# A change to a kernel

A Trainium2 kernel in Tile. Each change is traced through the code before it is run; then its result is given, and at the end why.

## The inputs

From the reference program:

~~~python
D_MODEL = 1024
BATCH = 1
SEQ = 256
DEPTH = 4
CTX_LEN = 256
GRID_W = 64
N_MIXERS = 3
N_HEADS = 16
HEAD_DIM = D_MODEL // N_HEADS
ATTN_SCALE = HEAD_DIM ** -0.5
WIN_ROWS_MAX = 8
WIN_COLS = 16
RPB_ROWS = 2 * WIN_ROWS_MAX - 1
RPB_COLS = 2 * WIN_COLS - 1
CONF_KERNEL = 31
SHORT_KERNEL = 3
D_FF = 4 * D_MODEL
N_MOD = 6
EPS = 1e-6
N_NA = (DEPTH + 2) // 3
N_CONF = (DEPTH + 1) // 3
N_SC = DEPTH // 3
kernel_name = "hybrid_na_conformer_shortconv_dit"
_first_inputs = setup_inputs
_narrow_inputs = setup_inputs
~~~

The reference program's inputs, by name, type and shape:

~~~text
x: float32 [1, 256, 1024]
c: float32 [1, 1024]
ctx: float32 [1, 256, 1024]
c_ctx: float32 [1024]
mod_w: float32 [4, 1024, 6144]
mod_b: float32 [4, 6144]
norm1_g: float32 [4, 1024]
norm2_g: float32 [4, 1024]
mlp_w1: float32 [4, 1024, 4096]
mlp_w2: float32 [4, 4096, 1024]
na_wqkv: float32 [2, 1024, 3072]
na_wo: float32 [2, 1024, 1024]
na_rpb: float32 [2, 16, 15, 31]
cv_w1: float32 [1, 1024, 2048]
cv_b1: float32 [1, 2048]
cv_dw: float32 [1, 31, 1024]
cv_dwb: float32 [1, 1024]
cv_ln_g: float32 [1, 1024]
cv_ln_b: float32 [1, 1024]
cv_w2: float32 [1, 1024, 1024]
cv_b2: float32 [1, 1024]
sc_win: float32 [1, 1024, 3072]
sc_conv: float32 [1, 3, 1024]
sc_wout: float32 [1, 1024, 1024]
final_g: float32 [1024]
~~~

## The kernel

This version passes the check below. Parts that the changes do not touch are left out, as marked.

~~~python
from contextlib import ExitStack
import concourse.bass as bass
import concourse.tile as tile
from concourse import mybir
from concourse.masks import make_identity
from concourse._compat import with_exitstack
F32 = mybir.dt.float32
F32R = mybir.dt.float32r
I32 = mybir.dt.int32
BF16 = mybir.dt.bfloat16
AF = mybir.ActivationFunctionType
ALU = mybir.AluOpType
AX = mybir.AxisListType
P = 128
D = 1024
KT = D // P
LAT = 256
CTXN = 256
NTOK = LAT + CTXN
DEPTH = 4
HEADS = 16
EPS = 1e-6
CONF_K = 31
CONF_PAD = 15
PITCH = 288
DELAY = 4
NU = 0
NW = 8
BIASB = 2
MODRATE = 0.6
VECTOR_TILES = (0, 1, 3)
VECTOR_RATE = 4
NEG = -1e30
class Net:
    def __init__(self, ctx, tc, t):
        self.tc, self.nc, self.t = tc, tc.nc, t
        pool = lambda name, bufs, **kw: ctx.enter_context(tc.tile_pool(name=name, bufs=bufs, **kw))
        self.const = pool("const", 1)
        self.res = pool("res", 1)
        self.work = pool("work", 1)
        self.dram = pool("dram", 1, space=bass.MemoryType.DRAM)
        self.psum = pool("psum", 1, space=bass.MemoryType.PSUM)
        self.n = 0
        self.mods = {}
        self.gs = {}
        self.back, self.rate, self.credit = [], 0.0, 0.0
    def name(self, s):
        self.n += 1
        return f"{s}_{self.n}"
    def tmp(self, shape=(P, NTOK), dtype=F32):
        return self.work.tile(list(shape), dtype, tag="t", bufs=7, name=self.name("t"))
    def small(self, cols=4):
        return self.work.tile([P, cols], F32, tag="small", bufs=24, name=self.name("s"))
    def hid(self, dtype=F32):
        return self.work.tile([P, NTOK], dtype, tag="h", bufs=22, name=self.name("h"))
    def act(self, k, part):
        return self.work.tile([P, NTOK], F32R, tag=f"a{part}{k}", name=self.name("a"))
    def ps(self, tag="mm"):
        bufs = {"mm": 6, "x": 2}[tag]
        return self.psum.tile([P, 512], F32, tag=tag, bufs=bufs, name=self.name(tag))
    def raw(self, shape):
        return self.work.tile([P] + list(shape), F32, tag="raw", bufs=4, name=self.name("raw"))
    def wtile(self, shape, dtype=F32R):
        return self.work.tile([P] + list(shape), dtype, tag="w", bufs=10, name=self.name("w"))
    def weights(self, w, k0, nk, segs, low=None):
        nc = self.nc
        wide = sum(n for _, n in segs)
        h = 1024 // wide
        parts = []
        for r0 in range(k0, k0 + P * nk, P * h):
            raw, hi, lo = self.raw([h, wide]), self.wtile([h, wide]), self.wtile([h, wide])
            o = 0
            for c0, n in segs:
                nc.sync.dma_start(out=raw[:, :, o:o + n],
                                  in_=w[r0:r0 + P * h, c0:c0 + n].rearrange("(k p) c -> p k c", p=P))
                o += n
            nc.scalar.activation(out=hi, in_=raw, func=AF.Copy)
            (low or nc.vector).tensor_tensor(out=lo, in0=raw, in1=hi.bitcast(F32), op=ALU.subtract)
            parts += [(hi[:, j], lo[:, j]) for j in range(h)]
        return parts
    def mm3(self, out, a, b, start, stop):
        mm = self.nc.tensor.matmul
        mm(out=out, lhsT=a[0], rhs=b[0], start=start, stop=False)
        mm(out=out, lhsT=a[0], rhs=b[1], start=False, stop=False)
        mm(out=out, lhsT=a[1], rhs=b[0], start=False, stop=stop)
    def gemm(self, w, segs, acts, cols, evac, k0=0, nk=KT, tall=False, first=False, low=None):
        outs = range(sum(n for _, n in segs) // P)
        each = cols if isinstance(cols, list) else [cols] * len(outs)
        each = [slice(*c) for c in each]
        pss = {}
        def step(d, k, part):
            if d not in pss:
                pss[d] = self.ps()
            s, c = slice(d * P, d * P + P), each[d]
            self.mm3(pss[d][:, c], (part[0][:, s], part[1][:, s]), (acts[k][0][:, c], acts[k][1][:, c]),
                     k == 0, k == nk - 1)
        block = 8 if tall else 4
        for b0 in range(0, nk, block):
            parts = self.weights(w, k0 + P * b0, block, segs, low)
            last = b0 + block == nk
            if first:
                for kk in range(block):
                    for d in outs:
                        step(d, b0 + kk, parts[kk])
                        if last and kk == block - 1:
                            evac(d, pss[d][:, each[d]], each[d])
                    self.tick()
                    yield
            else:
                for d in outs:
                    for kk in range(block):
                        step(d, b0 + kk, parts[kk])
                        if tall and kk == 3:
                            self.tick()
                            yield
                    if last:
                        evac(d, pss[d][:, each[d]], each[d])
                    self.tick()
                    yield
    def gemm_turns(self, chunks, acts, evac, nk=KT, first=False, between=None):
        for turn in range(2):
            c = slice(turn * LAT, turn * LAT + LAT)
            pss = {}
            def step(d, k, kk, parts, d0):
                if d // 2 not in pss:
                    pss[d // 2] = self.ps()
                out = pss[d // 2][:, (d % 2) * LAT:(d % 2) * LAT + LAT]
                s = slice((d - d0) * P, (d - d0) * P + P)
                self.mm3(out, (parts[kk][0][:, s], parts[kk][1][:, s]), (acts[k][0][:, c], acts[k][1][:, c]),
                         k == 0 and d % 2 == 0, k == nk - 1 and d % 2 == 1)
            def done(d):
                for e in (d - 1, d):
                    evac(e, pss[d // 2][:, (e % 2) * LAT:(e % 2) * LAT + LAT], c)
# ... lines 134 to 150 left out
            if turn == 0 and between is not None:
                between()
    def chunk_pair(self, w, segs, k0=0, low=None):
        return [(self.weights(w, k0 + 512 * i, 4, segs, low), 4 * i, 0) for i in range(2)]
    def run_all(self, *gens):
        for g in gens:
            for _ in g:
                pass
    @staticmethod
    def interleave(main, side, n_side, n_main):
        done = 0
        for i, _ in enumerate(main):
            while done * n_main < (i + 1) * n_side:
                next(side, None)
                done += 1
    def split(self, src, hi, lo, low=None):
        self.nc.scalar.activation(out=hi, in_=src, func=AF.Copy)
        (low or self.nc.vector).tensor_tensor(out=lo, in0=src, in1=hi.bitcast(F32), op=ALU.subtract)
    def tick(self):
        self.credit += self.rate
        while self.credit >= 1.0:
            self.credit -= 1.0
            self.back_step()
    def back_step(self):
        if self.back and next(self.back[0], 0) == 0:
            self.back.pop(0)
    def background(self, gen, rate):
        self.back.append(gen)
        self.rate = rate
    def finish_back(self, left=0):
        while len(self.back) > left:
            self.back_step()
        if not self.back:
            self.rate = self.credit = 0.0
    def mod_tile(self, layer):
        if layer not in self.mods:
            self.mods[layer] = self.res.tile([P, 6, 2, KT], F32, tag=f"mod{layer}", name=self.name("mod"))
            self.gs[layer] = self.res.tile([P, 2, 2, KT], F32, tag=f"gs{layer}", name=self.name("gs"))
        return self.mods[layer]
    def mod_rows(self, ps):
        nc = self.nc
        m = self.tmp([P, LAT])
        nc.scalar.copy(out=m, in_=ps[:, :LAT])
        tp = self.ps("x")
        for b in range(2):
            nc.tensor.transpose(out=tp[:, b * P:(b + 1) * P], in_=m[:, b * P:(b + 1) * P], identity=self.ident)
        return tp[:, :LAT].rearrange("p (b g c) -> p b g c", b=2, g=4)
    def mod_store(self, layer, m, s, j, src):
        nc = self.nc
        n = 2 * src.shape[2]
        c = slice(j, j + n)
        v = self.mod_tile(layer)[:, m, s, c]
        b = self.par("mod_b", layer * 48 + m * KT + j, n)
        two = lambda ap: ap.rearrange("p (h b) -> p h b", h=2)
        nc.vector.tensor_tensor(out=two(v), in0=src, in1=two(b), op=ALU.add)
        if m in (1, 4):
            g = self.par("norm1_g" if m == 1 else "norm2_g", layer * KT + j, n)
            nc.vector.scalar_tensor_tensor(out=self.gs[layer][:, m // 4, s, c], in0=v, scalar=1.0, in1=g,
                                           op0=ALU.add, op1=ALU.mult)
    def mod_first(self, q):
        nc = self.nc
        w = self.t["mod_w"][0]
        ps = self.ps("x")
        for k in range(KT):
            raw = self.hid().rearrange("p (m c) -> p m c", m=2)
            nc.sync.dma_start(out=raw, in_=w[k * P:(k + 1) * P, 0:2048].rearrange(
                "p (m q c) -> p m q c", m=2, q=4)[:, :, q])
            for g in range(4):
                nc.tensor.matmul(out=ps[32 * g:32 * g + 32, :P], lhsT=self.cw[:, k, :],
                                 rhs=raw[:, g // 2, (g % 2) * P:(g % 2) * P + P], start=k == 0, stop=k == KT - 1,
                                 tile_position=(0, 32 * g))
        rows = self.tmp([P, P])
        nc.scalar.copy(out=rows, in_=ps[:, :P])
        tp = self.ps("x")
        nc.tensor.transpose(out=tp[:, :P], in_=rows, identity=self.ident)
        cols = tp[:, :P].rearrange("p (m h b c) -> p m h b c", m=2, h=2, b=1)
        for m in range(2):
            for s in range(2):
                self.mod_store(0, m, s, 2 * q, cols[:, m, :, :, s])
    def mod_vectors(self, layer, vectors):
        nc = self.nc
        for m in vectors:
            streams = 1 if layer == DEPTH - 1 and m > 1 else 2
            for half in range(2):
                c0 = m * D + half * 512
                acc = [self.work.tile([P, 512], F32, tag="macc", bufs=2, name=self.name("macc")) for _ in range(streams)]
                for k in range(KT):
                    raw = self.work.tile([P, 512], F32, tag="mraw", bufs=4, name=self.name("mraw"))
                    nc.sync.dma_start(out=raw, in_=self.t["mod_w"][layer, k * P:(k + 1) * P, c0:c0 + 512])
                    c = [self.cw[:, k, s:s + 1] for s in range(2)]
                    if k == 0:
                        begun = [nc.vector.tensor_scalar(out=acc[0], in0=raw, scalar1=c[0], scalar2=None, op0=ALU.mult)]
                    else:
                        nc.vector.scalar_tensor_tensor(out=acc[0], in0=raw, scalar=c[0], in1=acc[0],
                                                       op0=ALU.mult, op1=ALU.add)
                    if streams == 2:
                        p = acc[1] if k == 0 else self.tmp()
                        begun.append(nc.scalar.activation(out=p, in_=raw, func=AF.Copy, scale=c[1]))
                        if k > 0:
                            nc.gpsimd.tensor_tensor(out=acc[1], in0=acc[1], in1=p, op=ALU.add)
                    if k == 0 and m == vectors[0] and half == 0:
                        for b in begun:
                            self.tc.keep_in_program_order(b)
                    if k % 2:
                        yield 1
                ps = self.ps("x")
                for s in range(2):
                    for h in range(2):
                        g = 2 * s + h
                        nc.tensor.matmul(out=ps[32 * g:32 * g + 32, :LAT], lhsT=self.ones[:, :32],
                                         rhs=acc[min(s, streams - 1)][:, h * LAT:(h + 1) * LAT], start=True, stop=True,
                                         tile_position=(0, 32 * g))
                rows = self.mod_rows(ps).rearrange("p b (s h) c -> p s h b c", s=2)
                for s in range(streams):
                    self.mod_store(layer, m, s, 4 * half, rows[:, s, :, :, 0])
    def mod1(self, layer, m, s, j):
        return self.mods[layer][:, m, s, j:j + 1]
    def load_params(self):
        nc, t = self.nc, self.t
# ... lines 270 to 275 left out
        cols = 0
# ... lines 277 to 287 left out
        self.params = self.const.tile([P, cols], F32, tag="params", name="params")
# ... lines 289 to 299 left out
        def turn(i):
            tp = self.ps()
            n = used[i]
            nc.tensor.transpose(out=tp[:, :n], in_=srcs[i][:n], identity=self.ident[:n, :n])
            c = sum(used[:i])
            nc.vector.tensor_copy(out=self.params[:, c:c + n], in_=tp[:, :n])
# ... lines 306 to 312 left out
    def cond(self):
        nc = self.nc
        self.cw = self.const.tile([P, KT, 32], F32, tag="cw", name="cw")
        nc.vector.memset(self.cw, 0.0)
        for i, n in enumerate(("c", "c_ctx")):
            nc.scalar.activation(out=self.cw[:, :, i:i + 1], in_=self.par(n, 0, KT).rearrange("p (k o) -> p k o", o=1),
                                 func=AF.Silu)
    def par(self, name, i, n=1):
        o = self.par_off[name] + i
        return self.params[:, o:o + n]
    def sq_begin(self):
        self.acc = self.work.tile([P, NTOK], F32, tag="acc", bufs=1, name=self.name("acc"))
        self.sq_last = {}
# ... lines 326 to 337 left out
    def sq_sums(self, s):
        nc = self.nc
        st = self.ps("x")
        for i in range(2):
            t = 2 * s + i
            for n, a in enumerate((self.acc, self.sq_last[t])):
                nc.tensor.matmul(out=st[:, i:i + 1], lhsT=a[:, t * P:(t + 1) * P], rhs=self.ones[:, 0:1],
                                 start=n == 0, stop=n == 1)
        return st[:, 0:2]
    def rstd(self, st, n=2):
        nc = self.nc
        v, s, r = self.small(), self.small(), self.small()
        v, s, r = v[:, :n], s[:, :n], r[:, :n]
        nc.vector.tensor_scalar(out=v, in0=st, scalar1=1.0 / D, scalar2=EPS, op0=ALU.mult, op1=ALU.add)
        nc.scalar.activation(out=s, in_=v, func=AF.Sqrt)
        nc.vector.reciprocal(out=r, in_=s)
        a, b, o = self.small()[:, :n], self.small()[:, :n], self.small()[:, :n]
        nc.vector.scalar_tensor_tensor(out=a, in0=v, scalar=-0.5, in1=r, op0=ALU.mult, op1=ALU.mult)
        nc.vector.tensor_tensor(out=b, in0=a, in1=r, op=ALU.mult)
        nc.vector.scalar_tensor_tensor(out=o, in0=b, scalar=1.5, in1=r, op0=ALU.add, op1=ALU.mult)
        return o
    def rstd_newton(self, st, n=2):
        nc = self.nc
        v, y, a, b = [self.small()[:, :n] for _ in range(4)]
        nc.vector.tensor_scalar(out=v, in0=st, scalar1=1.0 / D, scalar2=EPS, op0=ALU.mult, op1=ALU.add)
        nc.vector.tensor_scalar(out=y.bitcast(I32), in0=v.bitcast(I32), scalar1=-0.5, scalar2=1597463007.0,
                                op0=ALU.mult, op1=ALU.add)
        for _ in range(3):
            nc.vector.scalar_tensor_tensor(out=a, in0=v, scalar=-0.5, in1=y, op0=ALU.mult, op1=ALU.mult)
            nc.vector.tensor_tensor(out=b, in0=a, in1=y, op=ALU.mult)
            o = self.small()[:, :n]
            nc.vector.scalar_tensor_tensor(out=o, in0=b, scalar=1.5, in1=y, op0=ALU.add, op1=ALU.mult)
            y = o
        return y
    def spread(self, r, tag="x"):
        bc = self.ps(tag)
        for t in range(2):
            self.nc.tensor.matmul(out=bc[:, t * P:(t + 1) * P], lhsT=r[:, t:t + 1].broadcast_to([P, P]),
                                  rhs=self.ident, start=True, stop=True)
        return bc[:, :LAT]
    def norm(self, layer, which, s, st=None, ks=range(KT), bc=None):
        nc = self.nc
        if s == 0 and ks[0] == 0:
            self.acts = [(self.act(k, "h"), self.act(k, "l")) for k in range(KT)]
        if bc is None:
            bc = self.spread(self.rstd(self.sq_sums(s) if st is None else st))
        c = slice(s * LAT, (s + 1) * LAT)
        for k in ks:
            hi, lo = self.acts[k]
            sh = self.mod1(layer, 3 * which, s, k)
            t = self.tmp([P, LAT])
            nc.vector.scalar_tensor_tensor(out=t, in0=self.x[k][:, c], scalar=self.gs[layer][:, which, s, k:k + 1],
                                           in1=bc, op0=ALU.mult, op1=ALU.mult)
            nc.scalar.activation(out=hi[:, c], in_=t, func=AF.Identity, bias=sh)
            nc.vector.scalar_tensor_tensor(out=lo[:, c], in0=t, scalar=sh, in1=hi[:, c].bitcast(F32),
                                           op0=ALU.add, op1=ALU.subtract)
        return bc
    def update(self, layer, m, j, src, c):
        for s in range(c.start // LAT, c.stop // LAT):
            x = self.x[j][:, s * LAT:(s + 1) * LAT]
            o = s * LAT - c.start
            self.nc.vector.scalar_tensor_tensor(out=x, in0=src[:, o:o + LAT], scalar=self.mod1(layer, m, s, j),
                                                in1=x, op0=ALU.mult, op1=ALU.add)
    def project(self, w, acts, cols, evac, then, k0=0, first=False, low=None):
        last = lambda d, src, c: evac(4 + d, src, c)
        if cols[1] == LAT:
            self.run_all(self.gemm(w, [(0, 512)], acts, cols, evac, k0=k0, first=first))
            self.run_all(self.gemm(w, [(512, 512)], acts, cols, last, k0=k0))
            then(0)
            return
        if first:
            self.gemm_turns(self.chunk_pair(w, [(0, 512)], k0, low), acts, evac, first=True)
        else:
            self.run_all(self.gemm(w, [(0, 512)], acts, cols, evac, k0=k0))
        self.gemm_turns(self.chunk_pair(w, [(512, 512)], k0), acts, last, between=lambda: then(0))
        then(1)
    def mlp(self, layer, cols, then):
        nc, t = self.nc, self.t
        w1, w2 = t["mlp_w1"][layer], t["mlp_w2"][layer]
        acts = self.acts
        for q in range(4):
            hidden = {}
            def h_out(d, src, c):
                n = c.stop - c.start
                r, h = self.tmp([P, n]), self.tmp([P, n])
                nc.scalar.activation(out=r, in_=src, func=AF.Relu)
                nc.vector.scalar_tensor_tensor(out=h, in0=src, scalar=0.0, in1=r, op0=ALU.max, op1=ALU.mult)
                if d not in hidden:
                    hidden[d] = (self.hid(F32R), self.hid(F32R))
                self.split(h, hidden[d][0][:, c], hidden[d][1][:, c])
            for g in range(2):
                segs = [(q * D + g * 512, 512)]
                out = lambda d, src, c, g=g: h_out(4 * g + d, src, c)
                if q == 0 and g == 0 and cols[1] > LAT:
                    self.gemm_turns(self.chunk_pair(w1, segs), acts, out, first=True)
                else:
                    self.run_all(self.gemm(w1, segs, acts, cols, out, first=q == 0 and g == 0))
            if q == 0 and layer == 0:
                self.finish_back(1)
# ... lines 437 to 442 left out
            def x_out(j, src, c):
                self.update(layer, 5, j, src, c)
                self.sq_add(j, self.x[j], c)
            self.project(w2, hidden, cols, x_out, then, k0=q * D)
    def window_mask(self):
        nc = self.nc
        self.mask = self.const.tile([P, 64], F32, tag="mask", name="mask")
        for half in range(2):
            m = self.tmp([P, 64])
            off = 64 * half
            nc.gpsimd.memset(m, 0.0)
            nc.gpsimd.affine_select(out=m[:, 0:48], in_=m[:, 0:48], pattern=[[1, 48]], compare_op=ALU.is_ge, fill=NEG,
                                    base=8 - 63 - off, channel_multiplier=1)
            nc.gpsimd.affine_select(out=m[:, 16:64], in_=m[:, 16:64], pattern=[[-1, 48]], compare_op=ALU.is_ge, fill=NEG,
                                    base=63 + 7 - 16 + off, channel_multiplier=-1)
            nc.gpsimd.tensor_copy(out=self.mask[off:off + 64], in_=m[off:off + 64])
    def bias_tile(self, slot, h):
        nc = self.nc
        e = self.work.tile([P, 6, 64], F32, tag="bias", bufs=BIASB, name=self.name("e"))
# ... lines 462 to 470 left out
    @staticmethod
    def rows64(ap):
        return ap.rearrange("p (r c) -> p r c", c=64)
    def turned(self, ap):
        return self.rows64(ap)[:, :, ::-1]
    def attn_unit(self, q, k, h, unit, e):
# ... lines 477 to 480 left out
        def scores(out, qc, kc):
            nc.tensor.matmul(out=out, lhsT=q[:, qc], rhs=kh[:, kc], start=True, stop=False)
            nc.tensor.matmul(out=out, lhsT=q[p, qc], rhs=kl[p, kc], start=False, stop=True)
# ... lines 484 to 503 left out
    def attn_transpose(self, p, unit, pt):
        nc = self.nc
        tp = self.ps("x")
        for j in range(4):
            dst = j if unit < 2 else (j % 2) * 2 + j // 2
            nc.tensor.transpose(out=tp[:, dst * P:(dst + 1) * P], in_=p[:, j * P:(j + 1) * P], identity=self.ident)
        nc.scalar.copy(out=pt, in_=tp.rearrange("p (k n) -> p k n", k=4 if unit < 2 else 2))
    def attn_out(self, out, pt, v, hp, unit):
        nc = self.nc
        t0, n, c = (0, 4, slice(unit * P, unit * P + P)) if unit < 2 else (2, 2, slice(LAT, NTOK))
        for i in range(n):
            for hh in range(2):
                f = ((2 * hp + hh) % 8) * 64
                nc.tensor.matmul(out=out[64 * hh:64 * hh + 64, c], lhsT=v[t0 + i, hp // 4][:, f:f + 64],
                                 rhs=pt[:, hh, i], start=i == 0, stop=i == n - 1, tile_position=(0, 64 * hh))
    def attn_pairs(self, slot, hps, q, k, v, o, units):
        nc = self.nc
        items = [(hp, u, hh) for hp in hps for u in units for hh in range(2)]
        bias, soft, pt, out = {}, {}, {}, {}
        def finish(hp):
            ps = out.pop(hp)
            hi, lo = self.hid(F32R), self.hid(F32R)
            n = NTOK if len(units) > 2 else LAT
            src, a, b = self.turned(ps[:, :n]), self.rows64(hi[:, :n]), self.rows64(lo[:, :n])
            nc.scalar.activation(out=a, in_=src, func=AF.Copy)
            nc.vector.tensor_tensor(out=b, in0=src, in1=a.bitcast(F32), op=ALU.subtract)
            o[hp] = (hi, lo)
        lag = 2
        for i in range(len(items) + lag):
            if i < len(items):
                hp, u, hh = items[i]
                h = 2 * hp + hh
                if u == 0:
                    bias[h] = self.bias_tile(slot, h)
                soft[i] = self.attn_unit(q[h], k[h], h, u, bias[h])
            if i >= lag:
                hp, u, hh = items[i - lag]
                if hh == 0:
                    pt = self.wtile([2, 4, P] if u < 2 else [2, 2, LAT], F32)
                self.attn_transpose(soft.pop(i - lag), u, pt[:, hh])
                if hh == 1:
                    if u == 0:
                        out[hp] = self.ps()
                    self.attn_out(out[hp], pt, v, hp, u)
                    if u == units[-1]:
                        finish(hp)
            yield
    def attention(self, layer, slot, cols, then):
        nc, t = self.nc, self.t
        acts = self.acts
        w = t["na_wqkv"][slot]
        units = [0, 1, 2] if cols[1] == NTOK else [0, 1]
        q, k, v, o = {}, {}, {}, {}
        def values(g, turns):
            parts = {}
            ps = {}
            for tiles, ks in turns:
                for i in ks:
                    if i % 4 == 0 and i not in parts:
                        block = self.weights(w, i * P, 4, [(2 * D + g * 512, 512)])
                        parts.update({i + n: p for n, p in enumerate(block)})
                    for tt in tiles:
                        value(g, tt, i, parts[i], ps)
                    if i % 2:
                        self.tick()
        def value(g, tt, i, part, ps):
            if tt not in ps:
                ps[tt] = self.ps()
            s = slice(tt * P, (tt + 1) * P)
            self.mm3(ps[tt], (acts[i][0][:, s], acts[i][1][:, s]), part, i == 0, i == KT - 1)
            if i == KT - 1:
                v[tt, g] = self.work.tile([P, 512], F32, tag=f"u{4 * g + tt}", name=self.name("v"))
                nc.scalar.copy(out=v[tt, g], in_=ps[tt])
        def first_values():
            ps = {}
            pq = [self.ps(), self.ps()]
            out = qk_out(0)
            for i in range(KT):
                for tt in range(4):
                    value(0, tt, i, self.ahead_v[i], ps)
                for d in range(2):
                    s = slice(d * P, d * P + P)
                    self.mm3(pq[d], [x[:, s] for x in self.ahead_qk[i]], acts[i], i == 0, i == KT - 1)
                self.tick()
            for d in range(2):
                out(d, pq[d], slice(0, NTOK))
        halves = [slice(0, 64), slice(64, 128)]
        def qk_out(hp):
            def f(d, src, c):
                if d == 0:
                    for i, p in enumerate(halves):
                        x = q[2 * hp + i] = self.hid(F32R)
                        hi, lo = self.turned(x[p, c]), self.turned(x[halves[1 - i], c])
                        nc.scalar.activation(out=hi, in_=self.rows64(src[p]), func=AF.Copy, scale=0.125)
                        nc.vector.scalar_tensor_tensor(out=lo, in0=self.rows64(src[p]), scalar=0.125, in1=hi.bitcast(F32),
                                                       op0=ALU.mult, op1=ALU.subtract)
                    return
                low = self.hid(F32R)
                for i, p in enumerate(halves):
                    x = self.hid(F32R)
                    k[2 * hp + i] = (x, low)
                    nc.scalar.activation(out=x[p], in_=src[p], func=AF.Copy)
                    nc.vector.tensor_tensor(out=low[p], in0=src[p], in1=x[p].bitcast(F32), op=ALU.subtract)
                    nc.scalar.activation(out=x[halves[1 - i]], in_=src[p], func=AF.Copy)
            return f
        def qk(hp):
            yield from self.gemm(w, [(hp * P, P), (D + hp * P, P)], acts, [cols, (0, NTOK)], qk_out(hp), tall=True)
        by_stream = [((0, 1), range(KT)), ((2, 3), range(KT))]
        if layer == 0:
            first_values()
        else:
            values(0, by_stream)
        values(1, by_stream)
        if layer > 0:
            self.run_all(qk(0))
        n = 2 * len(units)
        pairs = self.attn_pairs(slot, range(8), q, k, v, o, units)
        rest = (x for hp in range(1, 8) for x in qk(hp))
        for _ in range(DELAY):
            next(rest)
        self.interleave(rest, pairs, n + NU, 4)
        wo = t["na_wo"][slot]
        self.finish_back(2)
        def first_half():
            for g in range(2):
                yield from self.gemm(wo, [(g * 512, 512)], o, cols, nk=4,
                                     evac=lambda d, src, c, g=g: self.update(layer, 2, 4 * g + d, src, c))
        self.interleave(first_half(), pairs, n + NW, 7)
        self.run_all(pairs)
        self.finish_back()
        self.sq_begin()
        def x_out(j, src, c):
            self.update(layer, 2, j, src, c)
            self.sq_add(j, self.x[j], c)
        o4 = {i: o[4 + i] for i in range(4)}
        if cols[1] == LAT:
            for g in range(2):
                self.run_all(self.gemm(wo, [(g * 512, 512)], o4, cols, k0=512, nk=4, first=g == 0,
                                       evac=lambda d, src, c, g=g: x_out(4 * g + d, src, c)))
            then(0)
            return
        chunks = [(self.weights(wo, 512, 4, [(g * 512, 512)]), 0, 4 * g) for g in range(2)]
        self.gemm_turns(chunks, o4, x_out, nk=4, first=True, between=lambda: then(0))
        then(1)
    def padded(self, j, pad):
        u = self.work.tile([P, 2, PITCH], F32, tag=f"u{j}", name=self.name("u"))
        self.nc.gpsimd.memset(u[:, :, 0:pad], 0.0)
        self.nc.gpsimd.memset(u[:, :, pad + LAT:], 0.0)
        return u
    def conv_taps(self, slot):
        nc = self.nc
        dw = self.t["cv_dw"][slot]
        src = self.tmp([P, 2, P])
        nc.gpsimd.memset(src[96:, 1, 96:], 0.0)
        for b in range(2):
# ... lines 659 to 662 left out
        taps = self.work.tile([P, 8, 32], F32, tag="acc", bufs=1, name=self.name("taps"))
        ps = self.ps("x")
# ... lines 665 to 667 left out
        mask = self.const.tile([P, 32], F32, tag="mask32", name="mask32")
# ... lines 669 to 672 left out
    def conformer(self, layer, slot, then):
        nc, t = self.nc, self.t
        cols = (0, NTOK)
        acts = self.acts
# ... lines 677 to 681 left out
        taps, mask = self.conv_taps(slot)
        def conv_vector(j, u, st):
            y = two(conv[j])[:, st]
            ys = [y, two(self.hid())[:, st] if j == 5 else y]
# ... lines 686 to 697 left out
        def tap_weights(j):
            tags = ["mraw"] * 2 if j < 6 else [f"a{p}{j - 6}" for p in "hl"]
            halves = [self.work.tile([P, 4, 4, 32], F32, tag=g, bufs=4 if j < 6 else 1, name=self.name("tapw")) for g in tags]
            for n, h in enumerate(halves):
                nc.gpsimd.tensor_tensor(
                    out=h, in0=mask.rearrange("p (a b c) -> p a b c", a=1, b=1).broadcast_to([P, 4, 4, 32]),
                    in1=taps[:, 4 * n:4 * n + 4, 4 * j:4 * j + 4].rearrange("p i (q o) -> p i q o", o=1).broadcast_to(
                        [P, 4, 4, 32]), op=ALU.mult)
            return halves
        def shifted(j, st):
            if j not in u4:
                u4[j] = [self.work.tile([P, 2, LAT + 8], F32, tag="h", bufs=22, name=self.name("u4")) for _ in range(4)]
                mem[j] = self.dram.tile([P, 2, PITCH], F32, tag=f"mem{j}", name=self.name("mem"))
            nc.sync.dma_start(out=mem[j][:, st], in_=glu[j][:, st])
            n = len(range(2)[st])
            for q in range(4):
                src = mem[j][32 * q:32 * q + 32, st]
                nc.sync.dma_start(out=u4[j][q][:, st, :LAT + 7], in_=bass.AP(
                    src.tensor, src.offset, [[8, 4], [2 * PITCH, 32], [PITCH, n], [1, LAT + 7]]))
        def conv_tensor(j, st):
            n = len(range(2)[st]) * LAT
            ps = self.ps()
            out = ps[:, :n].rearrange("p (s n) -> p s n", n=LAT)
            for i in range(8):
                for q in range(4):
                    nc.tensor.matmul(out=out[32 * q:32 * q + 32], lhsT=tapw[j][i // 4][:, i % 4, q],
                                     rhs=u4[j][q][:, st, i:i + LAT], start=i == 0, stop=i == 7, tile_position=(0, 32 * q))
            nc.scalar.activation(out=two(conv[j])[:, st], in_=out, func=AF.Identity, bias=self.par("cv_dwb", j))
        def run_some(n):
            while n and on_vector:
                g = on_vector.pop(0)
                if next(g, 0):
                    on_vector.append(g)
                    n -= 1
# ... lines 732 to 734 left out
            def out(d, src, c, g=g):
                j = 2 * g + d % 2
                if d < 2:
                    if j not in sig:
                        sig[j] = self.tmp()
                    nc.scalar.activation(out=sig[j][:, c], in_=src, func=AF.Sigmoid, bias=self.par("cv_b1", KT + j))
                    return
                if j not in glu:
                    glu[j] = self.padded(j, CONF_PAD)
                for s in range(c.start // LAT, c.stop // LAT):
                    o = s * LAT - c.start
                    nc.vector.scalar_tensor_tensor(out=glu[j][:, s, CONF_PAD:CONF_PAD + LAT], in0=src[:, o:o + LAT],
                                                   scalar=self.par("cv_b1", j), in1=sig[j][:, s * LAT:(s + 1) * LAT],
                                                   op0=ALU.add, op1=ALU.mult)
                if j == 5:
                    shifted(j, slice(1, 2))
                    conv[j] = self.hid()
                    on_vector.append(conv_vector(j, glu[j], slice(0, 1)))
                    next(on_vector[-1])
                elif j not in VECTOR_TILES:
                    shifted(j, slice(c.start // LAT, c.stop // LAT))
                elif c.stop == NTOK:
                    conv[j] = self.hid()
                    on_vector.append(conv_vector(j, glu[j], slice(0, 2)))
                    next(on_vector[-1])
# ... lines 760 to 776 left out
        for n, j in enumerate((4, 6, 7)):
            conv[j] = self.work.tile([P, NTOK], F32, tag=f"a{'hl'[n % 2]}{2 + n // 2}", name=self.name("conv"))
        run_some(1000)
        z = [(self.work.tile([P, NTOK], F32R, tag=f"u{k}", name=self.name("z")), self.hid(F32R)) for k in range(KT)]
# ... lines 781 to 813 left out
        for _ in other:
            pass
        gb = self.res.tile([P, 2, KT], F32, tag="gb", name="gb")
# ... lines 817 to 819 left out
        def evac(j, src, c):
            n = c.stop - c.start
            m = self.tmp([P, n])
            for s in range(c.start // LAT, c.stop // LAT):
                o = slice(s * LAT - c.start, s * LAT - c.start + LAT)
                nc.scalar.activation(out=m[:, o], in_=src[:, o], func=AF.Identity, scale=self.mod1(layer, 2, s, j),
                                     bias=gb[:, s, j:j + 1])
            nc.vector.tensor_tensor(out=self.x[j][:, c], in0=self.x[j][:, c], in1=m, op=ALU.add)
            self.sq_add(j, self.x[j], c)
        self.project(t["cv_w2"][slot], z, cols, evac, then, first=True, low=nc.gpsimd)
    def short_conv(self, layer, slot, then):
        nc, t = self.nc, self.t
        cols = (0, NTOK)
        acts = self.acts
# ... lines 834 to 836 left out
        for g in range(2):
            cg, cv = {}, {}
            def c_out(d, src, c):
                if d not in cg:
                    cg[d] = self.tmp()
                nc.scalar.copy(out=cg[d][:, c], in_=src)
            def v_out(d, src, c, g=g):
                j = 4 * g + d
                u = self.padded(j, 1)
                nc.vector.tensor_tensor(out=u[:, :, 1:1 + LAT], in0=two(src), in1=two(cg[d]), op=ALU.mult)
                y = cv[d] = self.hid()
                tap = lambda i: self.par("sc_conv", i * KT + j)
                nc.vector.tensor_scalar(out=two(y), in0=u[:, :, 0:LAT], scalar1=tap(0), scalar2=None, op0=ALU.mult)
                for i in range(1, 3):
                    nc.vector.scalar_tensor_tensor(out=two(y), in0=u[:, :, i:i + LAT], scalar=tap(i), in1=two(y),
                                                   op0=ALU.mult, op1=ALU.add)
            def b_out(d, src, c, g=g):
                m = self.tmp()
                nc.vector.tensor_tensor(out=m, in0=src, in1=cv[d], op=ALU.mult)
                hi, lo = self.hid(F32R), self.hid(F32R)
                self.split(m, hi, lo)
                out[4 * g + d] = (hi, lo)
            segs = [(D + g * 512, 512)]
            if g == 0:
                self.gemm_turns(self.chunk_pair(w, segs), acts, c_out, first=True)
            else:
                self.run_all(self.gemm(w, segs, acts, cols, c_out))
            self.run_all(self.gemm(w, [(2 * D + g * 512, 512)], acts, cols, v_out))
            self.run_all(self.gemm(w, [(g * 512, 512)], acts, cols, b_out))
        self.sq_begin()
        def x_out(j, src, c):
            self.update(layer, 2, j, src, c)
            self.sq_add(j, self.x[j], c)
        self.project(t["sc_wout"][slot], out, cols, x_out, then)
    def begin(self):
        nc, t = self.nc, self.t
        self.ident = self.const.tile([P, P], F32, tag="ident", name="ident")
        make_identity(nc, self.ident)
        self.ones_d = self.const.tile([P, P], F32, tag="ones_d", name="ones_d")
        nc.vector.memset(self.ones_d, 1.0 / D)
        self.ones = self.const.tile([P, 32], F32, tag="ones", name="ones")
        nc.vector.memset(self.ones, 1.0)
        self.x = [self.res.tile([P, NTOK], F32, tag=f"x{j}", name=f"x{j}") for j in range(KT)]
        st = self.small()
        engines = mybir.EngineType
        with self.tc.manual_schedule(engines={engines.PE, engines.DVE, engines.Activation}):
            params = self.load_params()
            next(params)
            next(params)
            for i in range(4):
                tok = self.raw([D])
                nc.sync.dma_start(out=tok, in_=t["x" if i < 2 else "ctx"][0, (i % 2) * P:(i % 2) * P + P, :])
                for half in range(2):
                    tp = self.ps()
                    for j in range(4):
                        nc.tensor.transpose(out=tp[:, j * P:(j + 1) * P],
                                            in_=tok[:, (4 * half + j) * P:(4 * half + j + 1) * P], identity=self.ident)
                    for j in range(4):
                        x, src = self.x[4 * half + j][:, i * P:(i + 1) * P], tp[:, j * P:(j + 1) * P]
                        if j == 3:
                            nc.scalar.copy(out=x, in_=src)
                        else:
                            nc.vector.tensor_copy(out=x, in_=src)
                junk = self.work.tile([P, D], BF16, tag="macc", bufs=2, name=self.name("junk"))
                nc.scalar.activation(out=junk, in_=tok, func=AF.Square, accum_out=st[:, i:i + 1])
            r = self.rstd_newton(st, 4)
            bc = self.work.tile([P, NTOK], F32, tag="acc", bufs=1, name=self.name("bc"))
            w = t["na_wqkv"][0]
            self.ahead_v, self.ahead_qk = [], []
            def quarter(q):
                self.mod_first(q)
                self.ahead_v += self.weights(w, q * 256, 2, [(2 * D, 512)])
                if q % 2 == 0:
                    self.ahead_qk += self.weights(w, q * 256, 4, [(0, P), (D, P)])
                if q == 0:
                    for s in range(2):
                        nc.scalar.copy(out=bc[:, s * LAT:s * LAT + LAT], in_=self.spread(r[:, 2 * s:2 * s + 2], "mm"))
                for s in range(2):
                    self.norm(0, 0, s, bc=bc[:, s * LAT:s * LAT + LAT], ks=range(2 * q, 2 * q + 2))
            quarter(0)
        for q in range(1, 4):
            quarter(q)
        for _ in params:
            pass
        self.window_mask()
    def end(self, out):
        nc = self.nc
        fg = self.raw([D])
        g = self.t["final_g"]
        nc.sync.dma_start(out=fg, in_=bass.AP(g.tensor, g.offset, [[0, P], [1, D]]))
        r = self.rstd(self.sq_sums(0))
        for t in range(2):
            for half in range(2):
                tp = self.ps()
                for j in range(4):
                    nc.tensor.transpose(out=tp[:, j * P:(j + 1) * P], in_=self.x[4 * half + j][:, t * P:(t + 1) * P],
                                        identity=self.ident)
                y = self.tmp()
                nc.vector.scalar_tensor_tensor(out=y, in0=tp, scalar=r[:, t:t + 1], in1=fg[:, half * 512:half * 512 + 512],
                                               op0=ALU.mult, op1=ALU.mult)
                nc.sync.dma_start(out=out[0, t * P:(t + 1) * P, half * 512:half * 512 + 512], in_=y)
    def run(self, out):
# ... lines 939 to 941 left out
        self.credit = -2.0
        both, lat = (0, NTOK), (0, LAT)
        for layer in range(DEPTH):
            slot = layer // 3
            live = both if layer < DEPTH - 1 else lat
            mixer_end = lambda s: self.norm(layer, 1, s)
            if layer % 3 == 0:
                self.attention(layer, slot, live, mixer_end)
# ... lines 950 to 953 left out
            if layer < DEPTH - 1:
# ... lines 955 to 957 left out
                def layer_end(s):
                    if s == 0:
                        self.finish_back()
                    self.norm(layer + 1, 0, s)
                self.mlp(layer, live, layer_end)
            else:
# ... lines 964 to 966 left out
def tile_hybrid_net(ctx: ExitStack, tc: tile.TileContext, *args):
    Net(ctx, tc, dict(zip(_INS, args[:-1]))).run(args[-1])
_INS = ["x", "c", "ctx", "c_ctx", "mod_w", "mod_b", "norm1_g", "norm2_g", "mlp_w1", "mlp_w2", "na_wqkv", "na_wo",
        "na_rpb", "cv_w1", "cv_b1", "cv_dw", "cv_dwb", "cv_ln_g", "cv_ln_b", "cv_w2", "cv_b2", "sc_win", "sc_conv",
        "sc_wout", "final_g"]
_OUTS = [((1, 256, 1024), "float32")]
def kernel(**inputs):
# ... lines 974 to 980 left out
    for name in _INS:
        a = _np.ascontiguousarray(inputs[name])
        arrays[f"in_{name}_dram"] = a
        args.append(nc.dram_tensor(f"in_{name}_dram", a.shape, _mybir.dt.from_np(a.dtype), kind="ExternalInput").ap())
    for i, (shape, dtype) in enumerate(_OUTS):
        dt = _mybir.dt.from_np(_np.dtype(dtype))
        args.append(nc.dram_tensor(f"out_{i}_dram", shape, dt, kind="ExternalOutput").ap())
# ... lines 988 to 993 left out
~~~

## The check

Each version is built for the chip and then run in the instruction-level simulator with its race detector on. The run must end, and the outputs must be finite and agree with the reference within bounds. A version can fail by a data race, a semaphore race, a deadlock, NaN or inf, wrong values, a read of memory that it has not written, or a refusal by the build. The simulator fills memory that was never written with NaN and refuses most reads of bytes that still belong to an earlier tile. Tile gives a tile its slot at its first write; tiles of one tag take their slots in the order in which the code first writes them, while other ready work may be reordered; a deadlock over slots is found when the kernel is built.

## Change 1, to the kernel above

~~~diff
--- before.py
+++ after.py
@@ -211,16 +211,23 @@
         nc = self.nc
         w = self.t["mod_w"][0]
         ps = self.ps("x")
+        raws = []
         for k in range(KT):
             raw = self.hid().rearrange("p (m c) -> p m c", m=2)
             nc.sync.dma_start(out=raw, in_=w[k * P:(k + 1) * P, 0:2048].rearrange(
                 "p (m q c) -> p m q c", m=2, q=4)[:, :, q])
+            raws.append(raw)
+        yield
+        for k in range(KT):
             for g in range(4):
                 nc.tensor.matmul(out=ps[32 * g:32 * g + 32, :P], lhsT=self.cw[:, k, :],
-                                 rhs=raw[:, g // 2, (g % 2) * P:(g % 2) * P + P], start=k == 0, stop=k == KT - 1,
+                                 rhs=raws[k][:, g // 2, (g % 2) * P:(g % 2) * P + P], start=k == 0, stop=k == KT - 1,
                                  tile_position=(0, 32 * g))
+            if k < KT - 1:
+                yield
         rows = self.tmp([P, P])
         nc.scalar.copy(out=rows, in_=ps[:, :P])
+        yield
         tp = self.ps("x")
         nc.tensor.transpose(out=tp[:, :P], in_=rows, identity=self.ident)
         cols = tp[:, :P].rearrange("p (m h b c) -> p m h b c", m=2, h=2, b=1)
@@ -382,16 +389,24 @@
         if bc is None:
             bc = self.spread(self.rstd(self.sq_sums(s) if st is None else st))
         c = slice(s * LAT, (s + 1) * LAT)
+        ts = {}
         for k in ks:
-            hi, lo = self.acts[k]
-            sh = self.mod1(layer, 3 * which, s, k)
-            t = self.tmp([P, LAT])
-            nc.vector.scalar_tensor_tensor(out=t, in0=self.x[k][:, c], scalar=self.gs[layer][:, which, s, k:k + 1],
+            ts[k] = self.tmp([P, LAT])
+            nc.vector.scalar_tensor_tensor(out=ts[k], in0=self.x[k][:, c], scalar=self.gs[layer][:, which, s, k:k + 1],
                                            in1=bc, op0=ALU.mult, op1=ALU.mult)
-            nc.scalar.activation(out=hi[:, c], in_=t, func=AF.Identity, bias=sh)
-            nc.vector.scalar_tensor_tensor(out=lo[:, c], in0=t, scalar=sh, in1=hi[:, c].bitcast(F32),
-                                           op0=ALU.add, op1=ALU.subtract)
+            if len(ks) > 2:
+                self.norm_parts(layer, which, s, k, ts[k])
+        if len(ks) == 2:
+            for k in ks:
+                self.norm_parts(layer, which, s, k, ts[k])
         return bc
+    def norm_parts(self, layer, which, s, k, t):
+        c = slice(s * LAT, (s + 1) * LAT)
+        hi, lo = self.acts[k]
+        sh = self.mod1(layer, 3 * which, s, k)
+        self.nc.scalar.activation(out=hi[:, c], in_=t, func=AF.Identity, bias=sh)
+        self.nc.vector.scalar_tensor_tensor(out=lo[:, c], in0=t, scalar=sh, in1=hi[:, c].bitcast(F32),
+                                            op0=ALU.add, op1=ALU.subtract)
     def update(self, layer, m, j, src, c):
         for s in range(c.start // LAT, c.stop // LAT):
             x = self.x[j][:, s * LAT:(s + 1) * LAT]
@@ -548,12 +563,39 @@
                     if u == units[-1]:
                         finish(hp)
             yield
+    def value(self, v, acts, g, tt, i, part, ps):
+        if tt not in ps:
+            ps[tt] = self.ps()
+        s = slice(tt * P, (tt + 1) * P)
+        self.mm3(ps[tt], (acts[i][0][:, s], acts[i][1][:, s]), part, i == 0, i == KT - 1)
+        if i == KT - 1:
+            v[tt, g] = self.work.tile([P, 512], F32, tag=f"u{4 * g + tt}", name=self.name("v"))
+            self.nc.scalar.copy(out=v[tt, g], in_=ps[tt])
+    def qk_parts(self, q, k, hp, d, src, c):
+        nc = self.nc
+        halves = [slice(0, 64), slice(64, 128)]
+        if d == 0:
+            for i, p in enumerate(halves):
+                x = q[2 * hp + i] = self.hid(F32R)
+                hi, lo = self.turned(x[p, c]), self.turned(x[halves[1 - i], c])
+                nc.scalar.activation(out=hi, in_=self.rows64(src[p]), func=AF.Copy, scale=0.125)
+                nc.vector.scalar_tensor_tensor(out=lo, in0=self.rows64(src[p]), scalar=0.125, in1=hi.bitcast(F32),
+                                               op0=ALU.mult, op1=ALU.subtract)
+            return
+        low = self.hid(F32R)
+        for i, p in enumerate(halves):
+            x = self.hid(F32R)
+            k[2 * hp + i] = (x, low)
+            nc.scalar.activation(out=x[p], in_=src[p], func=AF.Copy)
+            nc.vector.tensor_tensor(out=low[p], in0=src[p], in1=x[p].bitcast(F32), op=ALU.subtract)
+            nc.scalar.activation(out=x[halves[1 - i]], in_=src[p], func=AF.Copy)
     def attention(self, layer, slot, cols, then):
         nc, t = self.nc, self.t
         acts = self.acts
         w = t["na_wqkv"][slot]
         units = [0, 1, 2] if cols[1] == NTOK else [0, 1]
-        q, k, v, o = {}, {}, {}, {}
+        q, k, v = self.first if layer == 0 else ({}, {}, {})
+        o = {}
         def values(g, turns):
             parts = {}
             ps = {}
@@ -563,55 +605,14 @@
                         block = self.weights(w, i * P, 4, [(2 * D + g * 512, 512)])
                         parts.update({i + n: p for n, p in enumerate(block)})
                     for tt in tiles:
-                        value(g, tt, i, parts[i], ps)
+                        self.value(v, acts, g, tt, i, parts[i], ps)
                     if i % 2:
                         self.tick()
-        def value(g, tt, i, part, ps):
-            if tt not in ps:
-                ps[tt] = self.ps()
-            s = slice(tt * P, (tt + 1) * P)
-            self.mm3(ps[tt], (acts[i][0][:, s], acts[i][1][:, s]), part, i == 0, i == KT - 1)
-            if i == KT - 1:
-                v[tt, g] = self.work.tile([P, 512], F32, tag=f"u{4 * g + tt}", name=self.name("v"))
-                nc.scalar.copy(out=v[tt, g], in_=ps[tt])
-        def first_values():
-            ps = {}
-            pq = [self.ps(), self.ps()]
-            out = qk_out(0)
-            for i in range(KT):
-                for tt in range(4):
-                    value(0, tt, i, self.ahead_v[i], ps)
-                for d in range(2):
-                    s = slice(d * P, d * P + P)
-                    self.mm3(pq[d], [x[:, s] for x in self.ahead_qk[i]], acts[i], i == 0, i == KT - 1)
-                self.tick()
-            for d in range(2):
-                out(d, pq[d], slice(0, NTOK))
-        halves = [slice(0, 64), slice(64, 128)]
-        def qk_out(hp):
-            def f(d, src, c):
-                if d == 0:
-                    for i, p in enumerate(halves):
-                        x = q[2 * hp + i] = self.hid(F32R)
-                        hi, lo = self.turned(x[p, c]), self.turned(x[halves[1 - i], c])
-                        nc.scalar.activation(out=hi, in_=self.rows64(src[p]), func=AF.Copy, scale=0.125)
-                        nc.vector.scalar_tensor_tensor(out=lo, in0=self.rows64(src[p]), scalar=0.125, in1=hi.bitcast(F32),
-                                                       op0=ALU.mult, op1=ALU.subtract)
-                    return
-                low = self.hid(F32R)
-                for i, p in enumerate(halves):
-                    x = self.hid(F32R)
-                    k[2 * hp + i] = (x, low)
-                    nc.scalar.activation(out=x[p], in_=src[p], func=AF.Copy)
-                    nc.vector.tensor_tensor(out=low[p], in0=src[p], in1=x[p].bitcast(F32), op=ALU.subtract)
-                    nc.scalar.activation(out=x[halves[1 - i]], in_=src[p], func=AF.Copy)
-            return f
         def qk(hp):
-            yield from self.gemm(w, [(hp * P, P), (D + hp * P, P)], acts, [cols, (0, NTOK)], qk_out(hp), tall=True)
+            yield from self.gemm(w, [(hp * P, P), (D + hp * P, P)], acts, [cols, (0, NTOK)],
+                                 lambda d, src, c: self.qk_parts(q, k, hp, d, src, c), tall=True)
         by_stream = [((0, 1), range(KT)), ((2, 3), range(KT))]
-        if layer == 0:
-            first_values()
-        else:
+        if layer > 0:
             values(0, by_stream)
         values(1, by_stream)
         if layer > 0:
@@ -886,6 +887,8 @@
             for i in range(4):
                 tok = self.raw([D])
                 nc.sync.dma_start(out=tok, in_=t["x" if i < 2 else "ctx"][0, (i % 2) * P:(i % 2) * P + P, :])
+                junk = self.work.tile([P, D], BF16, tag="macc", bufs=2, name=self.name("junk"))
+                nc.scalar.activation(out=junk, in_=tok, func=AF.Square, accum_out=st[:, i:i + 1])
                 for half in range(2):
                     tp = self.ps()
                     for j in range(4):
@@ -897,25 +900,51 @@
                             nc.scalar.copy(out=x, in_=src)
                         else:
                             nc.vector.tensor_copy(out=x, in_=src)
-                junk = self.work.tile([P, D], BF16, tag="macc", bufs=2, name=self.name("junk"))
-                nc.scalar.activation(out=junk, in_=tok, func=AF.Square, accum_out=st[:, i:i + 1])
             r = self.rstd_newton(st, 4)
             bc = self.work.tile([P, NTOK], F32, tag="acc", bufs=1, name=self.name("bc"))
             w = t["na_wqkv"][0]
-            self.ahead_v, self.ahead_qk = [], []
-            def quarter(q):
-                self.mod_first(q)
-                self.ahead_v += self.weights(w, q * 256, 2, [(2 * D, 512)])
-                if q % 2 == 0:
-                    self.ahead_qk += self.weights(w, q * 256, 4, [(0, P), (D, P)])
-                if q == 0:
-                    for s in range(2):
-                        nc.scalar.copy(out=bc[:, s * LAT:s * LAT + LAT], in_=self.spread(r[:, 2 * s:2 * s + 2], "mm"))
+            wv, wqk = [], []
+            self.first = q, k, v = {}, {}, {}
+            def products():
+                pv, pq = {}, [self.ps(), self.ps()]
+                for i in range(KT):
+                    for tt in range(4):
+                        self.value(v, self.acts, 0, tt, i, wv[i], pv)
+                        yield
+                    for d in range(2):
+                        c = slice(d * P, d * P + P)
+                        self.mm3(pq[d], [x[:, c] for x in wqk[i]], self.acts[i], i == 0, i == KT - 1)
+                        yield
+                for d in range(2):
+                    self.qk_parts(q, k, 0, d, pq[d], slice(0, NTOK))
+            def finish(mods, n):
+                for _ in mods:
+                    pass
                 for s in range(2):
-                    self.norm(0, 0, s, bc=bc[:, s * LAT:s * LAT + LAT], ks=range(2 * q, 2 * q + 2))
-            quarter(0)
-        for q in range(1, 4):
-            quarter(q)
+                    self.norm(0, 0, s, bc=bc[:, s * LAT:s * LAT + LAT], ks=range(2 * n, 2 * n + 2))
+                wv.extend(self.weights(w, n * 256, 2, [(2 * D, 512)]))
+                if n % 2 == 0:
+                    wqk.extend(self.weights(w, n * 256, 4, [(0, P), (D, P)]))
+            mods = self.mod_first(0)
+            for _ in range(5):
+                next(mods)
+            for s in range(2):
+                nc.scalar.copy(out=bc[:, s * LAT:s * LAT + LAT], in_=self.spread(r[:, 2 * s:2 * s + 2], "mm"))
+            finish(mods, 0)
+            next(params, None)
+            main = products()
+            for n in range(1, 4):
+                mods = self.mod_first(n)
+                next(mods)
+                for _ in range(8):
+                    next(main)
+                    next(mods)
+                next(main)
+                finish(mods, n)
+                for _ in range(3):
+                    next(main)
+            for _ in main:
+                pass
         for _ in params:
             pass
         self.window_mask()
~~~

### Trace

1. The hunks in order.
 - `mod_first` becomes a generator. It keeps all eight `h` tiles in `raws`, and uses two `x` banks and one `t` tile.
 - `norm` splits into two loops, with `norm_parts` holding the `hi`/`lo` writes (tags `ah`, `al`, `t`).
 - `value` and `qk_parts` become methods (tags `u0..u7`, `h`, `mm`).
 - `attention` takes `q, k, v` from `self.first` at layer 0. `first_values`, with its eight `self.tick()` calls, goes away.
 - `begin` moves the `junk` squares (tag `macc`, column of `st`) before the transposes.
 - `begin` also replaces `quarter` by `products`, `finish` and one more `next(params, None)`, all at the indentation of the `with self.tc.manual_schedule(...)` block (tags `w`, `raw`, `mm`, `x`, `h`, `t`).

2. Yields of `mod_first`. Yield 1 comes after the eight DMAs. In the second loop `if k < KT - 1: yield` gives yields 2 to 8 after k=0..6. k=7 runs on into the `rows` copy and yield 9; the transpose and stores follow.
 For n=0, `for _ in range(5): next(mods)` reaches k=3, and `finish` drains k=4..7, rows, transpose and stores.
 For n≥1, one `next` plus eight lands on yield 9, with the copy to `rows` issued. No StopIteration is raised: the only exhaustion is inside `for _ in mods`.

3. Yields of `products`: six per i (four `value`, two `mm3` on `pq`), 48 in all. Each n consumes 8+1+3 = 12, that is two values of i.
 - n=1 runs i=0,1. It needs `wv[0..1]`, `wqk[0..1]` and acts 0,1, all made by `finish(mods, 0)`.
 - n=2 runs i=2,3. `wv[2..3]` and acts 2,3 come from `finish(mods, 1)`, and `wqk[2..3]` from n=0.
 - n=3 runs i=4,5. `finish(mods, 2)` appended `wv[4..5]` and `wqk[4..7]`.
 - The tail loop runs i=6,7 after `finish(mods, 3)`, then `qk_parts`.
 36 of 48 yields are used before the tail, so `next(main)` never runs dry. `self.acts` is read at run time, after `norm` with `s == 0 and ks[0] == 0` has set it. Every operand has its writer earlier in the program.

4. Manual order and tag `w` (10 slots). Could a writer wait for a reader that stands behind it on the same engine chain?
 `weights` with 512 columns and nk=2 has h=2: one trip, two tiles. With 256 columns and nk=4, h=4: again two tiles. The totals are 4 after n=0, 6 after n=1, 10 after n=2 and 12 after n=3.
 Tiles 11 and 12 need the slots of the first `wv` pair. Those tiles hold i=0 and i=1, last read at unit 10 of `main` (i=1, tt=3), issued by the `for _ in range(3)` of n=1. `finish(mods, 3)` is traced after 33 units. The ACT write of tile 11 therefore waits on PE work that is far ahead of it and depends on nothing later. The old order put all 12 before the consumer; the new one is the easier for in-order engines.

5. PSUM tag `mm` (6 slots). `products` holds four `pv` and two `pq`, all six, from n=1 to the end. Does anything ask for `mm` meanwhile?
 `mod_first` uses `self.ps("x")`; `norm` is given `bc`, so there is no `spread`; `weights` uses none. The two `spread(..., "mm")` tiles and the `next(params, None)` turns come before `main` starts, and are evacuated by ACT and DVE copies already issued. Any rest of `params` would call `self.ps()` only after `main` is exhausted, when `scalar.copy` into `v` and `qk_parts` have been traced. No seventh live tile exists.

6. Tag `x` (2 slots). Per n: `ps`, freed by the `rows` copy, and `tp`, freed by the four `mod_store` pairs at the start of `finish`. The next `ps` is first written after those, so at most two live at once and each release precedes the next need.

7. Interleaved accumulation. `mod_first` groups sit in an `x` bank, one 32-partition quadrant per g; `pv` and `pq` are whole separate banks. The Trainium skill states that a start flag clears bits over the output's own bank and the quadrants written, so `main` matmuls or `spread` between k steps cannot disturb a half-done `ps`. Inside one bank, the order start at k=0 to stop at k=7 is unchanged.

8. n=0..2 ask for 24 raws, but n=0's are all read by the end of `finish(mods, 0)`, before n=2's DMAs are traced. Each n holds 8 raws, with later ones possibly prefetched into free slots. `qk_parts` adds five at the end, which fits 22.

9. Tag `t` (7 slots). For n: one `rows`, then two `ts` for each s. With two held at once, `ts[k]` for k=2n,2n+1 is written on DVE, then `hi` on ACT, then `lo` on DVE. `lo` of the second k waits on an ACT op whose input DVE has already produced. Five per n, released in order. No cycle appears.

10. Does `norm` lose work? For `len(ks) > 2`, `norm_parts` runs inside the first loop, as the old body did. For 2 it runs in the second loop. A one-element `ks` would skip it, yet the printed calls are `ks=range(2 * n, 2 * n + 2)` and the default `range(KT)` only. `norm_parts` rebuilds `c`, `hi`, `lo` and `sh` identically, and `ts[k]` holds the right k.

11. `junk`. Four BF16 tiles in two `macc` slots, written only by ACT, in order; the third waits on ACT's own first. `st[:, i:i+1]` is complete for all four before `rstd_newton`. `tok` still has the PE and ACT readers, and four `raw` slots serve the four toks. The first `weights` raw waits for tok 0's transposes and square, both already issued.

12. `params`. `mod_store` for n=0 reads `mod_b` and `norm1_g` after two `next` calls, exactly as many as before `quarter(0)` earlier. The third step only adds columns. Lines 289 to 312 are partly left out; `turn` as printed uses one `mm` tile and a DVE copy. `next(params, None)` tolerates an ended generator.

13. Names. `self.first = q, k, v = {}, {}, {}` binds one tuple and unpacks the same dicts. `products` fills v[0..3,0], q[0], q[1], k[0] and k[1]. `attention` at layer 0 reads them, skips `values(0)`, runs `values(1)` and `qk(1..7)`. `qk_parts` repeats the old body, with `self.turned` and `self.rows64` reachable and `cols` of (0, NTOK). `ahead_v` and `ahead_qk` have no printed reader left. `hp` in the lambda belongs to each `qk` frame.

14. Lost ticks: eight fewer calls delay the background generators by about five steps at a rate of 0.6. Does a gate get read before it is made? `self.finish_back(2)` runs the queue down before `first_half` calls `update(layer, 2, ...)`, and `self.finish_back()` drains it before `sq_begin`. Only pacing moves. How the background queue is filled is in left-out lines of `run`.

15. Weighing: the riskiest new access is the ACT and DVE write of the eleventh and twelfth `w` tiles in `finish(mods, 3)` under in-order engines. It closes because `next(main)` has already issued every read of the first pair. The six-bank hold closes because `mod_first` stays on `x`. No fault was met; the forecast is a pass, with the remaining doubt in left-out lines and changed pacing.

Verdict before the run: it passes the check (chance of passing: 85 in 100).

### Result

The version passed the check.

## Why change 1 passed

A near version deadlocked:

~~~text
DeadlockException: Deadlock detected!
Tile e_282_1350 (needed by I-1351, InstDMACopy from kernel.py::480) is waiting for a slot of tag 'bias' of pool 'work' (bufs=2); all of that tag's slots are held by e_218_1106, e_224_1122.
Tile mm_99_455 (needed by I-456, InstMatmult from kernel.py::310) is waiting for a slot of tag 'mm' of pool 'psum' (bufs=6); all of that tag's slots are held by mm_84_358, mm_85_359, mm_86_360, mm_87_368, mm_88_376, mm_89_384.
Tile raw_156_802 (needed by I-805, InstDMACopy from kernel.py::74) is waiting for a slot of tag 'raw' of pool 'work' (bufs=4); all of that tag's slots are held by raw_118_578, raw_121_584, raw_139_702, raw_153_796.
[cut]
~~~

From that version to this one:

~~~diff
--- before.py
+++ after.py
@@ -932,4 +932,5 @@
                 nc.scalar.copy(out=bc[:, s * LAT:s * LAT + LAT], in_=self.spread(r[:, 2 * s:2 * s + 2], "mm"))
             finish(mods, 0)
+            next(params, None)
             main = products()
             for n in range(1, 4):
@@ -941,6 +942,4 @@
                 next(main)
                 finish(mods, n)
-                if n == 1:
-                    next(params, None)
                 for _ in range(3):
                     next(main)
~~~

The likeliest break was the six `mm` slots. `products` holds all of them, two in `pq` and four in `pv`, from its first six units until the i=7 products are done. Only the copies into `v` and `qk_parts`, after i=7, release them. Any seventh `mm` tile traced in between has no slot.

What keeps this right is `next(params, None)` standing before `main = products()`. The generator body, with its `self.ps()` calls, does not start until the first `next(main)`. So a `turn` tile is written and copied out by DVE before the six are taken. Any remaining `params` steps would come after `for _ in main`.

The near version stepped `params` at `if n == 1`, after `finish(mods, n)`, when nine units of `main` had run. The message says `mm_99_455`, needed by matmult I-456, waits while `mm_84_358` to `mm_89_384` hold all six. The message gives line 310, which by the diffs' line numbers is the `nc.tensor.transpose` in `turn` (line 303 before the first hunk adds seven lines); the call of `turn` itself is in left-out lines. `manual_schedule` lists PE, so the transpose likely stands in PE order ahead of the units that would free a slot. The `bias` and `raw` waits are likely consequences.

The rule is in the code: `"mm": 6`, against six live accumulators. That such a cycle is found while building is stated in the check; the message names the tiles in it.

On a chip. No chip run of this version is shown, and a pass in the simulator leaves that open.

The trace in hindsight. The forecast was right. Step 5 decided it: it named the six held banks and put `next(params, None)` before `main`. The recounts hold: 48 units, 36 before the tail, 12 tiles of tag `w` with the first pair last read at unit 10, five `t` tiles per n.

Step 15 ranked the eleventh and twelfth `w` tiles as the riskiest access, with the six-bank hold second; the near run shows the banks were the tighter place. Step 12's "only adds columns" leans on left-out lines of `load_params`, and step 14's pacing on left-out lines of `run`. The pass settles both doubts for the simulator.

To carry over. When a generator that holds every slot of a PSUM tag is interleaved with other work under a manual schedule, check that each other user of that tag is traced before its first step or after its last.
